# Rebalancing prompt attention: 32 units in the opening pipeline, two interleaved units per sample step

A Trainium2 kernel in raw Bass, reviewed for correctness before it was run.

## The reference

~~~python
import math
import jax, jax.numpy as jnp
from jax import lax
import numpy as np
D_MODEL = 1024
BATCH = 1
SEQ = 512
DEPTH = 1
DEC_BATCH = 8
DEC_SEQ = 8
PAST_LEN = 2048
PAGE_SIZE = 128
HEAD_DIM = 64
MIX_WIDTH = D_MODEL
WIDTH_A = MIX_WIDTH // 2
WIDTH_B = MIX_WIDTH - WIDTH_A
N_HEADS_A = WIDTH_A // HEAD_DIM
N_HEADS_B = WIDTH_B // (2 * HEAD_DIM)
DILATED_CFG = ((128, 1), (512, 4), (2048, 16))
WIN_MAX = 2048
D_FF = 256 * math.ceil(8 * D_MODEL / 3 / 256)
CONV_W = 3
ROPE_THETA = 10000.0
Q_BLOCK = 128
EPS = 1e-5
DEEPNORM_ALPHA = (2 * DEPTH) ** 0.25
DEEPNORM_BETA = (8 * DEPTH) ** -0.25
kernel_name = 'dilated_diffattn_convffn_hybrid_step'
def layer_norm(x, g, b):
    xf = x.astype(jnp.float32)
    mu = jnp.mean(xf, -1, keepdims=True)
    var = jnp.mean(jnp.square(xf - mu), -1, keepdims=True)
    return ((xf - mu) * lax.rsqrt(var + EPS)).astype(x.dtype) * g + b
def rms_norm(x, g):
    xf = x.astype(jnp.float32)
    return (xf * lax.rsqrt(jnp.mean(jnp.square(xf), -1, keepdims=True) + EPS)).astype(x.dtype) * g
def rope(x, pos):
    half = HEAD_DIM // 2
    inv = 1.0 / (ROPE_THETA ** (jnp.arange(half, dtype=jnp.float32) / half))
    ang = pos.astype(jnp.float32)[:, None] * inv[None, :]
    shape = (pos.shape[0],) + (1,) * (x.ndim - 3) + (half,)
    cos = jnp.cos(ang).reshape(shape)
    sin = jnp.sin(ang).reshape(shape)
    xf = x.astype(jnp.float32)
    x1, x2 = xf[..., :half], xf[..., half:]
    return jnp.concatenate([x1 * cos - x2 * sin, x2 * cos + x1 * sin], -1).astype(x.dtype)
def dilated_mix(q, k, v, q_idx):
    outs, lses = [], []
    for window, dil in DILATED_CFG:
        offs = dil * jnp.arange(window // dil + 1, dtype=jnp.int32)
        idx = q_idx[:, None] - offs[None, :]
        valid = idx >= 0
        idx = jnp.maximum(idx, 0)
        kg = jnp.take(k, idx, axis=1)
        vg = jnp.take(v, idx, axis=1)
        s = jnp.einsum('bqhd,bqkhd->bhqk', q, kg).astype(jnp.float32)
        s = jnp.where(valid[None, None], s, -jnp.inf)
        lse = jax.nn.logsumexp(s, axis=-1)
        p = jnp.exp(s - lse[..., None]).astype(v.dtype)
        outs.append(jnp.einsum('bhqk,bqkhd->bqhd', p, vg))
        lses.append(lse)
    w = jax.nn.softmax(jnp.stack(lses, 0), axis=0).astype(q.dtype)
    return jnp.einsum('ibhq,ibqhd->bqhd', w, jnp.stack(outs, 0))
def dilated_prompt(q, k, v):
    B, S, H, dh = q.shape
    starts = jnp.arange(S // Q_BLOCK, dtype=jnp.int32) * Q_BLOCK
    def blk(s0):
        qb = lax.dynamic_slice_in_dim(q, s0, Q_BLOCK, axis=1)
        return dilated_mix(qb, k, v, s0 + jnp.arange(Q_BLOCK, dtype=jnp.int32))
    o = lax.map(blk, starts)
    return jnp.moveaxis(o, 0, 1).reshape(B, S, H, dh)
def diff_core(q, k, v, mask, lam):
    s = jnp.einsum('bqhcd,bkhcd->bhcqk', q, k).astype(jnp.float32)
    s = jnp.where(mask, s, -jnp.inf)
    p = jax.nn.softmax(s, axis=-1)
    a = (p[:, :, 0] - lam * p[:, :, 1]).astype(v.dtype)
    return jnp.einsum('bhqk,bkhe->bqhe', a, v)
def diff_prompt(q, k, v, lam):
    B, S = q.shape[:2]
    kpos = jnp.arange(S, dtype=jnp.int32)
    starts = jnp.arange(S // Q_BLOCK, dtype=jnp.int32) * Q_BLOCK
    def blk(s0):
        qb = lax.dynamic_slice_in_dim(q, s0, Q_BLOCK, axis=1)
        qpos = s0 + jnp.arange(Q_BLOCK, dtype=jnp.int32)
        return diff_core(qb, k, v, kpos[None, :] <= qpos[:, None], lam)
    o = lax.map(blk, starts)
    return jnp.moveaxis(o, 0, 1).reshape(B, S, N_HEADS_B, 2 * HEAD_DIM)
def layer(x, c, pos, conv_buf, attend_a, attend_b, lam, lam_init, w_ada, b_ada, w_in, w_o,
          subln_g, ln1_g, ln1_b, w_up, b_up, w_conv, b_conv, w_down, b_down, ln2_g, ln2_b):
    B, S, _ = x.shape
    mod = (jax.nn.silu(c) @ w_ada + b_ada).reshape(B, 6, 1, D_MODEL)
    shift1, scale1, gate1, shift2, scale2, gate2 = [mod[:, i] for i in range(6)]
    h = x * (1 + scale1) + shift1
    proj = h @ w_in
    qa, ka, va, qb, kb, vb = jnp.split(
        proj, [WIDTH_A, 2 * WIDTH_A, 3 * WIDTH_A, 3 * WIDTH_A + WIDTH_B, 3 * WIDTH_A + 2 * WIDTH_B], axis=-1)
    qa = rope(qa.reshape(B, S, N_HEADS_A, HEAD_DIM), pos) * HEAD_DIM ** -0.5
    ka = rope(ka.reshape(B, S, N_HEADS_A, HEAD_DIM), pos)
    va = va.reshape(B, S, N_HEADS_A, HEAD_DIM)
    qb = rope(qb.reshape(B, S, N_HEADS_B, 2, HEAD_DIM), pos) * HEAD_DIM ** -0.5
    kb = rope(kb.reshape(B, S, N_HEADS_B, 2, HEAD_DIM), pos)
    vb = vb.reshape(B, S, N_HEADS_B, 2 * HEAD_DIM)
    oa, win_state = attend_a(qa, ka, va)
    ob = rms_norm(attend_b(qb, kb, vb, lam), subln_g) * (1.0 - lam_init)
    mixed = jnp.concatenate([oa.reshape(B, S, WIDTH_A), ob.reshape(B, S, WIDTH_B)], -1) @ w_o
    x = layer_norm(DEEPNORM_ALPHA * x + gate1 * mixed, ln1_g, ln1_b)
    h = x * (1 + scale2) + shift2
    u = h @ w_up + b_up
    ext = jnp.concatenate([conv_buf.astype(u.dtype), u], 1)
    uc = b_conv + sum(ext[:, j:j + S] * w_conv[j] for j in range(CONV_W))
    a, g = jnp.split(uc, 2, axis=-1)
    y = (jax.nn.gelu(a, approximate=False) * g) @ w_down + b_down
    x = layer_norm(DEEPNORM_ALPHA * x + gate2 * y, ln2_g, ln2_b)
    kv_rows = (kb.reshape(B, S, N_HEADS_B, 2 * HEAD_DIM), vb)
    return x, win_state, kv_rows, ext[:, S:]
def setup_inputs(seed: int = 0) -> dict:
    key = jax.random.key(seed)
    ks = jax.random.split(key, 32)
    f32 = jnp.float32
    n_pages = PAST_LEN // PAGE_SIZE
    n_used = DEC_BATCH * n_pages
    n_pool = n_used + n_used // 4
    win_len = min(WIN_MAX, PAST_LEN)
    def nrm(k, shape, scale=1.0):
        return jax.random.normal(k, shape, f32) * scale
    col = jnp.arange(3 * MIX_WIDTH)
    is_v = ((col >= 2 * WIDTH_A) & (col < 3 * WIDTH_A)) | (col >= 3 * WIDTH_A + 2 * WIDTH_B)
    w_in = nrm(ks[12], (DEPTH, D_MODEL, 3 * MIX_WIDTH), D_MODEL ** -0.5) * jnp.where(is_v, DEEPNORM_BETA, 1.0)
    page_table = jax.random.permutation(ks[9], n_pool)[:n_used].reshape(DEC_BATCH, n_pages).astype(jnp.int32)
    return {
        'x_prompt': nrm(ks[0], (BATCH, SEQ, D_MODEL)),
        'x_sample': nrm(ks[1], (DEC_BATCH, DEC_SEQ, D_MODEL)),
        'cache_win_k': nrm(ks[2], (DEPTH, DEC_BATCH, win_len, N_HEADS_A, HEAD_DIM)),
        'cache_win_v': nrm(ks[3], (DEPTH, DEC_BATCH, win_len, N_HEADS_A, HEAD_DIM)),
        'cache_k': nrm(ks[4], (DEPTH, n_pool, PAGE_SIZE, N_HEADS_B, 2 * HEAD_DIM)),
        'cache_v': nrm(ks[5], (DEPTH, n_pool, PAGE_SIZE, N_HEADS_B, 2 * HEAD_DIM)),
        'state_conv': nrm(ks[6], (DEPTH, DEC_BATCH, CONV_W - 1, 2 * D_FF)),
        'page_table': page_table,
        'c_prompt': nrm(ks[7], (BATCH, D_MODEL)),
        'c_sample': nrm(ks[8], (DEC_BATCH, D_MODEL)),
        'w_ada': nrm(ks[10], (DEPTH, D_MODEL, 6 * D_MODEL), D_MODEL ** -0.5),
        'b_ada': nrm(ks[11], (DEPTH, 6 * D_MODEL), 0.02),
        'w_in': w_in,
        'w_o': nrm(ks[13], (DEPTH, MIX_WIDTH, D_MODEL), MIX_WIDTH ** -0.5 * DEEPNORM_BETA),
        'lambda_q1': nrm(ks[14], (DEPTH, HEAD_DIM), 0.1),
        'lambda_k1': nrm(ks[15], (DEPTH, HEAD_DIM), 0.1),
        'lambda_q2': nrm(ks[16], (DEPTH, HEAD_DIM), 0.1),
        'lambda_k2': nrm(ks[17], (DEPTH, HEAD_DIM), 0.1),
        'subln_g': 1.0 + nrm(ks[18], (DEPTH, 2 * HEAD_DIM), 0.02),
        'ln1_g': 1.0 + nrm(ks[19], (DEPTH, D_MODEL), 0.02),
        'ln1_b': nrm(ks[20], (DEPTH, D_MODEL), 0.02),
        'w_up': nrm(ks[21], (DEPTH, D_MODEL, 2 * D_FF), D_MODEL ** -0.5),
        'b_up': nrm(ks[22], (DEPTH, 2 * D_FF), 0.02),
        'w_conv': nrm(ks[23], (DEPTH, CONV_W, 2 * D_FF), CONV_W ** -0.5),
        'b_conv': nrm(ks[24], (DEPTH, 2 * D_FF), 0.02),
        'w_down': nrm(ks[25], (DEPTH, D_FF, D_MODEL), D_FF ** -0.5 * DEEPNORM_BETA),
        'b_down': nrm(ks[26], (DEPTH, D_MODEL), 0.02),
        'ln2_g': 1.0 + nrm(ks[27], (DEPTH, D_MODEL), 0.02),
        'ln2_b': nrm(ks[28], (DEPTH, D_MODEL), 0.02),
    }
def reference(x_prompt, x_sample, cache_win_k, cache_win_v, cache_k, cache_v, state_conv, page_table,
              c_prompt, c_sample, w_ada, b_ada, w_in, w_o, lambda_q1, lambda_k1, lambda_q2, lambda_k2,
              subln_g, ln1_g, ln1_b, w_up, b_up, w_conv, b_conv, w_down, b_down, ln2_g, ln2_b):
    f32 = jnp.float32
    B, S, _ = x_prompt.shape
    DB, DS, _ = x_sample.shape
    P = page_table.shape[1] * cache_k.shape[2]
    pos_p = jnp.arange(S, dtype=jnp.int32)
    pos_s = P + jnp.arange(DS, dtype=jnp.int32)
    lp = min(WIN_MAX, S)
    hp, hs = x_prompt, x_sample
    wkp_l, wvp_l, wks_l, wvs_l, kp_l, vp_l, ks_l, vs_l, cp_l, cs_l = ([] for _ in range(10))
    for l in range(DEPTH):
        lam_init = 0.8 - 0.6 * math.exp(-0.3 * l)
        lam = (jnp.exp(jnp.sum(lambda_q1[l].astype(f32) * lambda_k1[l].astype(f32)))
               - jnp.exp(jnp.sum(lambda_q2[l].astype(f32) * lambda_k2[l].astype(f32))) + lam_init)
        wts = (w_ada[l], b_ada[l], w_in[l], w_o[l], subln_g[l], ln1_g[l], ln1_b[l], w_up[l], b_up[l],
               w_conv[l], b_conv[l], w_down[l], b_down[l], ln2_g[l], ln2_b[l])
        def attend_a_prompt(q, k, v):
            return dilated_prompt(q, k, v), (k[:, S - lp:], v[:, S - lp:])
        hp, (wkp, wvp), (kp, vp), cp = layer(
            hp, c_prompt, pos_p, jnp.zeros((B, CONV_W - 1, 2 * D_FF), hp.dtype),
            attend_a_prompt, diff_prompt, lam, lam_init, *wts)
        cwk, cwv = cache_win_k[l], cache_win_v[l]
        ck, cv = cache_k[l], cache_v[l]
        def attend_a_sample(q, k, v):
            L = cwk.shape[1]
            kk = jnp.concatenate([cwk.astype(k.dtype), k], 1)
            vv = jnp.concatenate([cwv.astype(v.dtype), v], 1)
            o = dilated_mix(q, kk, vv, L + jnp.arange(DS, dtype=jnp.int32))
            return o, (kk[:, DS:], vv[:, DS:])
        def attend_b_sample(q, k, v, lam_):
            pk = ck[page_table].reshape(DB, P, N_HEADS_B, 2, HEAD_DIM).astype(k.dtype)
            pv = cv[page_table].reshape(DB, P, N_HEADS_B, 2 * HEAD_DIM).astype(v.dtype)
            kk = jnp.concatenate([pk, k], 1)
            vv = jnp.concatenate([pv, v], 1)
            j = jnp.arange(P + DS, dtype=jnp.int32)
            s = jnp.arange(DS, dtype=jnp.int32)
            mask = (j[None, :] < P) | ((j[None, :] - P) <= s[:, None])
            return diff_core(q, kk, vv, mask, lam_)
        hs, (wks, wvs), (ksn, vsn), cs = layer(
            hs, c_sample, pos_s, state_conv[l], attend_a_sample, attend_b_sample, lam, lam_init, *wts)
        wkp_l.append(wkp); wvp_l.append(wvp); wks_l.append(wks); wvs_l.append(wvs)
        kp_l.append(kp); vp_l.append(vp); ks_l.append(ksn); vs_l.append(vsn)
        cp_l.append(cp); cs_l.append(cs)
    return (hp, hs,
            jnp.stack(wkp_l, 0), jnp.stack(wvp_l, 0), jnp.stack(wks_l, 0), jnp.stack(wvs_l, 0),
            jnp.stack(kp_l, 0), jnp.stack(vp_l, 0), jnp.stack(ks_l, 0), jnp.stack(vs_l, 0),
            jnp.stack(cp_l, 0), jnp.stack(cs_l, 0))
_drawn_inputs = setup_inputs
def setup_inputs(seed=0):
    import zlib
    import numpy as np
    out = dict(_drawn_inputs(seed))
    spreads = {}
    factors = {'lambda_q1': 200.0,
     'lambda_k1': 3.403,
     'subln_g': 69.967,
     'ln1_g': 2.741,
     'ln1_b': 2.845,
     'b_up': 3.754,
     'b_conv': 8.0,
     'b_down': 18.325,
     'ln2_g': 29.978,
     'ln2_b': 26.356}
    for name, (base, spread) in spreads.items():
        noise = np.random.default_rng([zlib.crc32(name.encode()), seed]).standard_normal(out[name].shape)
        drawn = base * np.exp(spread * noise) if base else spread * noise
        out[name] = __import__('jax').numpy.asarray(drawn.astype(out[name].dtype))
    for name, factor in factors.items():
        out[name] = (out[name] * factor).astype(out[name].dtype)
    return out
~~~

## The kernel before

This version passed the check below.

Parts that the change does not touch are left out, as marked.

~~~python
from contextlib import ExitStack
import concourse.bass as bass
from concourse import mybir
P = 128
F32 = mybir.dt.float32
F32R = mybir.dt.float32r
I32 = mybir.dt.int32
ALU = mybir.AluOpType
ACT = mybir.ActivationFunctionType
AX_X = mybir.AxisListType.X
D = 1024
KT_D = D // P
SEQ = 512
TP = SEQ // P
DB, DS = 8, 8
NS = DB * DS
NT = SEQ + NS
HALF_NT = NT // 2
PAST = 2048
PAGE = 128
N_PAGES = PAST // PAGE
WID = 512
MAPS = 8
DFF = 2816
FT = DFF // P
CH = 512
N_SLOTS = 4
SLOT = KT_D * CH
NEG = 3.0e38
BIG = 1.0e30
EPS = 1e-5
ALPHA = 2.0 ** 0.25
LAM_INIT = 0.2
C = 1 + DB
A_TILES = 10
B_TILES = N_PAGES
CHUNKS = [("ada", i) for i in range(4)] + [("in", i) for i in range(6)] \
    + [("o", i) for i in range(2)] + [("up", i) for i in range(11)] + [("down", i) for i in range(6)]
SLOT_OF = [0, 1, 2, 3] + [0, 1] * 3 + [i % 2 for i in range(19)]
CHUNK_AT = {c: i for i, c in enumerate(CHUNKS)}
# ... lines 41 to 44 left out
FIRST_LATE = CHUNK_AT[("o", 0)]
PIECES = [(n, k) for n in range(FIRST_LATE, len(CHUNKS)) for k in range(0, 6 if CHUNKS[n] in (("down", 2), ("down", 5)) else 8, 2)]
LATE_UNIT = {4: 3, 5: 6, 6: 10, 7: 13, 8: 16, 9: 20, 10: 23, 11: 26}
COPY_UNIT = {1: (0, "k"), 4: (0, "v"), 8: (1, "k"), 11: (1, "v"), 14: (2, "k"), 18: (2, "v"), 21: (3, "k"), 24: (3, "v")}
# ... lines 49 to 53 left out
def build(nc, a, o, spill):
    ctx = ExitStack()
    with ctx:
        def sb(name, shape, dt=F32):
            return ctx.enter_context(nc.sbuf_tensor(name, shape, dt))
        def sem(name):
            return ctx.enter_context(nc.semaphore(name))
        wide = [ctx.enter_context(nc.psum_tensor(f"wide{i}", [P, 1024], F32)) for i in range(4)]
# ... lines 62 to 64 left out
        with ExitStack() as once:
            ring, x_sb, ht, room = (once.enter_context(nc.sbuf_tensor(name, shape, F32)) for name, shape in shared)
# ... lines 67 to 131 left out
        NK, NV = 3, 4
# ... lines 133 to 172 left out
        NG_BUF = 6
# ... lines 174 to 269 left out
        up_u = sem("up_taken")
        up_c0 = sem("conv_started")
        up_x = sem("ext_ready")
        up_cv = sem("conv_done")
        up_ge = sem("gelu_done")
        up_gt = sem("gated")
        halo = sem("halo_zeroed")
        us_mm = sem("last_rows_transposed")
        us_a = sem("last_rows_copied")
        dn_mm = sem("down_product")
        dn_d = sem("down_taken")
        y_out = sem("y_ready")
        stored = sem("stored")
        conv_st = [sem(f"conv_state_stored_{i}") for i in range(2)]
        x_back = sem("x_reloaded")
        spilled = sem("x1_spilled")
        spilled_last = sem("x1_last_tile_spilled")
        up0_high = sem("up0_high")
        up0_dve, up0_pool = sem("up0_rest_dve"), sem("up0_rest_pool")
        x1_back = sem("x1_reloaded")
        win_high = sem("w_in_high")
        win_pool = sem("w_in_rest_pool")
        win_dve = sem("w_in_rest_dve")
        win_free = sem("w_in_slice_used")
        wl_high = sem("late_weights_high")
        wl_rest = sem("late_weights_rest")
        wo_high = sem("w_o_high")
        ht_hi = sem("ht_high")
        ht_rest = sem("ht_rest_dve")
        ht_rest_p = sem("ht_rest_pool")
        mt_rest = sem("mt_rest")
        mt_hi = sem("mixed_high")
        g_split = sem("gated_split")
        g_used = sem("gated_used")
        n2_var, n2_rt, n2_fac = sem("norm2_variance"), sem("norm2_root"), sem("norm2_factors")
        n2_scaled, n2_w = sem("norm2_scaled"), sem("norm2_weighted")
        y_last = sem("y_sample_ready")
        st_done = sem("sample_tile_of_h2")
        copied = sem("window_copied")
        pb_s, pb_min, pb_exp = sem("pb_scores"), sem("pb_masked"), sem("pb_exp")
        pb_t, pb_pt, pb_pv, pb_o = sem("pb_transposed"), sem("pb_pt_copied"), sem("pb_pv"), sem("pb_out_taken")
        sa_ph = sem("sa_pt_copied_act")
        mt_a = sem("mixed_taken_act")
        block = ctx.enter_context(nc.Block())
        WO_TILES = [0, 1, TP, 2, 3]
        st_after = {1: [0, 1], 2: [2, 3], **{j: [j + 1] for j in range(3, 10)}}
        units = [(s, t) for s in range(6) for t in range(TP + 1)]
        rope_units = [n for n, (s, t) in enumerate(units) if s in (0, 1, 3, 4)]
        v_units = [n for n, (s, t) in enumerate(units) if s in (2, 5)]
        tr_units = [n for n in rope_units if not (units[n][0] in (1, 4) and units[n][1] == TP)]
        pa = [(0, n, qb) for n in range(8) for qb in range(4)] \
            + [(1, 2 * h + c, qb) for h in range(4) for qb in range(4) for c in range(2)]
        NU = 16
        pb = pa[NU:]
        PER = len(pb) // (2 * DB)
        sa = [(m, b) for b in range(DB) for m in range(2)]
        groups = {0: [4, 4, 2], 1: [4, 4, 4, 4]}
        NG = [sum(len(groups[m]) for m, b in sa[:w]) for w in range(17)]
        def d_units(n):
            return sum(k in rope_units for k in range(n + 1))
        def a_units(n):
            return sum(k in v_units for k in range(n + 1))
        last_t, last_store, n_stored = [], [], [0] * 4
        user = [None] * 4
        for r, n in enumerate(rope_units):
            sec, t = units[n]
            last_t.append(None if user[r % 4] is None else tr_units.index(user[r % 4]) + 1)
            last_store.append(n_stored[r % 4])
            if not (sec in (1, 4) and t == TP):
                user[r % 4] = n
                n_stored[r % 4] += sec in (1, 4)
        def ht_high_count(phase, k):
            return 9 * phase + (6 if k is None else k + 1 if k < 5 else k + 2)
        def up_bank(k):
            return wide[k % 3][:, :].rearrange("p (h t) -> p h t", h=2)[:, :, 0:HALF_NT]
        def slot_count(n):
            return 16 * sum(2 if CHUNKS[i][0] == "up" else 1 for i in range(n + 1) if SLOT_OF[i] == SLOT_OF[n])
        def k_count(m, w, g):
            G = NG[w] + g
            return 64 * (G // NK + 1)
        def v_count(m, w, g):
            G = NG[w] + g
            return 64 * (G // NV + 1)
        flat_k = {0: a["cache_win_k"][0], 1: a["cache_k"][0]}
        flat_v = {0: a["cache_win_v"][0], 1: a["cache_v"][0]}
        def values_by_act(w, g):
            return sa[w][0] == 1 and g >= 2
        def load_key_tail(eng, w):
            G = NG[w] + 2
            ks = G % NK
            if G >= NK:
                eng.wait_ge(kg_t, G - NK + 1)
            win_k = flat_k[0][sa[w][1]].rearrange("(g r) h d -> g r (h d)", r=16)
            for i in range(4):
                eng.dma_start(kraw[ks][32 * i:32 * i + 32, 0:2, :], win_k[96:128, 8 + i:16:4, :]).then_inc(kg_in[ks], 16)
        def load_new_keys(eng, w):
            m, b = sa[w]
            eng.dma_start(kn[0:DS, :], k_s[DS * b:DS * b + DS, m, :]).then_inc(kn_in, 16)
        def load_new_values(eng, w):
            m, b = sa[w]
            eng.dma_start(vn[0:DS, :], v_s[DS * b:DS * b + DS, m, :]).then_inc(vn_in, 16)
        def page_numbers(eng, b, g):
            at = N_PAGES * b + 4 * g
            _, numbers = nc.values_load_multi_w_load_instructions(pages[0:1, at:at + 4], engines=[eng.engine],
                                                                  min_val=0, max_val=a["cache_k"].shape[1] - 1)
            return numbers
        def load_values(eng, w, g):
            m, b = sa[w]
            win_v = flat_v[0][b].rearrange("(g r) h d -> g r (h d)", r=16)
            G = NG[w] + g
# ... lines 380 to 396 left out
        def _(sp):
# ... lines 398 to 501 left out
            def load_keys(w, g):
                m, b = sa[w]
                G = NG[w] + g
# ... lines 505 to 684 left out
        def _(act):
# ... lines 686 to 746 left out
            load_new_values(act, 0)
            for u, (m, n, qb) in enumerate(pa[:NU]):
                act.wait_ge(pa_min, u + 1)
                if u >= 2:
                    act.wait_ge(pa_t, u - 1)
                w = P * (qb + 1)
                nc.scalar.activation(p_b[:, u % 2, 0:w], s_m[:, u % 2, 0:w], ACT.Exp, bias=mn[:, u:u + 1], scale=-1.0,
                                     accum_out=rs[:, u:u + 1]).then_inc(pa_exp, 1)
            act.wait_ge(pa_pv, NU)
            def probs_b(y):
                u = NU + y
                act.wait_ge(pb_min, y + 1)
                if y >= 2:
                    act.wait_ge(pb_t, y - 1)
                w = P * (pb[y][2] + 1)
                nc.scalar.activation(p_b[:, y % 2, 0:w], s_m[:, y % 2, 0:w], ACT.Exp, bias=mn[:, u:u + 1], scale=-1.0,
                                     accum_out=rs[:, u:u + 1]).then_inc(pb_exp, 1)
            def copy_b(y):
                act.wait_ge(pb_t, y + 1)
                if y >= 2:
                    act.wait_ge(pb_pv, y - 1)
                w = P * (pb[y][2] + 1)
                nc.scalar.activation(pt_b[:, y % 2, 0:w], bk(6)[:, 0:w], ACT.Copy).then_inc(pb_pt, 1)
            def take_out(w):
                act.wait_ge(sa_pv, w + 1)
                nc.scalar.activation(o_s[:, w, :], bk(4)[:, 0:P], ACT.Copy).then_inc(sa_o, 1)
            act.wait_ge(tail_zero, 1)
            for w, (m, b) in enumerate(sa):
                n = 32 * sum(groups[m])
                act.wait_ge(sa_min, w + 1)
                for h in range(2):
                    if w >= 1:
                        act.wait_ge(sa_t, 2 * (w - 1) + h + 1)
                    src = sm_s[:, h, 0:n] if m == 0 else bk(h)[:, 0:n]
                    whole = P * (n // P)
                    tiled = p_s[:, h, 0:whole].rearrange("p (u m t) -> p u t m", m=32, t=4)
                    nc.scalar.activation(tiled, src[:, 0:whole].rearrange("p (u t m) -> p u t m", t=4, m=32), ACT.Exp,
                                         bias=blk_o[:, h:h + 1], scale=-1.0, accum_out=rs_s[:, h, w:w + 1])
                    if n > whole:
                        rest = p_tail[:, h, :].rearrange("p (m t) -> p t m", t=4)[:, 0:2, :]
                        nc.scalar.activation(rest, src[:, whole:n].rearrange("p (t m) -> p t m", m=32), ACT.Exp, bias=blk_o[:, h:h + 1], scale=-1.0,
                                             accum_out=rs_x[:, h, w:w + 1])
                    nc.scalar.activation(p_s[:, h, n:n + 32], sm_n[:, h, :], ACT.Exp, bias=blk_o[:, h:h + 1], scale=-1.0,
                                         accum_out=rs_n[:, h, w:w + 1]).then_inc(sa_exp, 1)
                if w + 1 < len(sa) and sa[w + 1][0] == 0:
                    load_key_tail(act, w + 1)
                if w:
                    probs_b(PER * w - 1)
                    copy_b(PER * w - 2)
                    take_out(w - 1)
                if values_by_act(w, 2):
                    load_values(act, w, 2)
                probs_b(PER * w)
                if w:
                    copy_b(PER * w - 1)
                act.wait_ge(sa_t, 2 * w + 2)
                if w >= 1:
                    act.wait_ge(sa_pv, w)
                full = P * len(groups[m])
                nc.scalar.activation(pt_s[:, 1, 0:full], bk(3)[:, 0:full], ACT.Copy).then_inc(sa_ph, 1)
                if values_by_act(w, 3):
                    load_values(act, w, 3)
                probs_b(PER * w + 1)
                copy_b(PER * w)
            probs_b(len(pb) - 1)
            copy_b(len(pb) - 2)
            take_out(len(sa) - 1)
            copy_b(len(pb) - 1)
            act.wait_ge(rms_sq, 1)
            nc.scalar.activation(rms[:, 1, :], rms[:, 0, :], ACT.Sqrt).then_inc(rms_rt, 1)
            def high_of_wo(q):
                n, k = PIECES[q]
                act.wait_ge(w_in_slot[SLOT_OF[n]], slot_count(n))
                nc.scalar.activation(pair_of(n, slice(k, k + 2))[0], slot(SLOT_OF[n])[:, k:k + 2, :], ACT.Copy).then_inc(wo_high, 1)
            for q in range(4):
                high_of_wo(q)
            for f in range(KT_D):
                act.wait_ge(mt_mm, f + 1)
                nc.scalar.activation(ht[:, f, 0:SEQ], bk(4 + (f + 1) % 4), ACT.Copy, scale=1.0 if f < 4 else g8[:, 0:1])\
                    .then_inc(mt_a, 1)
            for q in range(4, 8):
                high_of_wo(q)
            act.wait_ge(sa_q, 1)
            nc.scalar.activation(ob_q, ob_q, ACT.Sqrt).then_inc(sa_r, 1)
            act.wait_ge(mt_mm, 8)
            for j in range(8):
                act.wait_ge(gb_mm, j + 1)
                which, kind, half = j // 4, (j // 2) % 2, j % 2
                g = gate if which == 0 else gate2
                rows = P if kind == 0 else NS
                nc.scalar.activation(g[0:rows, kind, CH * half:CH * half + CH], bk(j % 2)[0:rows, :], ACT.Copy)\
                    .then_inc(gb_a, 1)
            for t in range(TP + 1):
                act.wait_ge(n_var, t + 1)
                nc.scalar.activation(mv[:, 2:3], mv[:, 1:2], ACT.Sqrt).then_inc(n_rt, 1)
            high_of_ht(1, h2_mm, h2_d, h2_a, 24, 32, lambda f: bk(f))
            act.wait_ge(halo, 1)
            for k in range(2 * FT):
                f = k // 2 + FT * (k % 2)
                act.wait_ge(up_mm, k + 1)
                if k >= 2:
                    act.wait_ge(up_x, k - 1)
                    act.wait_ge(up_cv, k - 1)
                pair = up_bank(k)
                nc.scalar.activation(u_b[:, k % 2, 2:2 + NT].rearrange("p (h t) -> p h t", h=2), pair, ACT.Identity,
                                     bias=vec_t[:, 0, 48 + f:49 + f]).then_inc(up_u, 1)
                act.wait_ge(up_u, k + 1)
                if k >= 2:
                    if k % 2 == 0:
                        act.wait_ge(up_ge, k // 2)
                    else:
                        act.wait_ge(up_gt, k // 2)
                nc.scalar.activation(cv[:, k % 2, :], u_b[:, k % 2, 2:2 + NT], ACT.Identity,
                                     bias=vec_t[:, 2, 44 + f:45 + f], scale=vec_t[:, 2, f:f + 1]).then_inc(up_c0, 1)
                if k % 2 == 1:
                    act.wait_ge(up_cv, k)
# ... lines 863 to 881 left out
        def _(dve):
# ... lines 883 to 1018 left out
            def turn_keys(w, g, tiles=None):
                m, b = sa[w]
                G = NG[w] + g
# ... lines 1022 to 1029 left out
            dve.wait_ge(tables, 16 * 8)
            for s in range(NU + 3):
                if s < NU:
                    m, n, qb = pa[s]
                    w = P * (qb + 1)
# ... lines 1035 to 1039 left out
                    nc.vector.tensor_tensor_reduce(out=s_m[:, s % 2, 0:w], in0=bk(s % 2)[:, 0:w],
                                                   in1=maskt[:, m, SEQ - w:SEQ], scale=1.0, scalar=NEG, op0=ALU.add,
                                                   op1=ALU.min, accum_out=mn[:, s:s + 1]).then_inc(pa_min, 1)
                if 0 <= (x := s - 2) < NU:
                    w = P * (pa[x][2] + 1)
                    dve.wait_ge(pa_t, x + 1)
                    if x >= 2:
                        dve.wait_ge(pa_pv, x - 1)
                    nc.vector.tensor_copy(pt_b[:, x % 2, 0:w], bk(2 + x % 2)[:, 0:w]).then_inc(pa_pt, 1)
                if 0 <= (x := s - 3) < NU:
                    m, n, qb = pa[x]
                    if x == 0:
# ... lines 1052 to 1056 left out
                    nc.vector.tensor_scalar(mixv[:, qb, 64 * n:64 * n + 64], bk(4 + x % 2)[:, 64 * (n % 2):64 * (n % 2) + 64],
                                            rcp[:, x:x + 1], None, ALU.mult).then_inc(pa_o, 1)
                if s == NU - 4:
                    dve.wait_ge(w_used, CHUNK_AT[("in", 5)] + 1)
                if s >= NU - 2:
                    i = s - (NU - 2)
                    if i < 4:
                        turn_keys(0, i // 2, (2 * (i % 2), 2 * (i % 2) + 1))
            def mask_b(y):
                w = P * (pb[y][2] + 1)
                dve.wait_ge(pb_s, y + 1)
                if y >= 2:
                    dve.wait_ge(pb_exp, y - 1)
                else:
                    dve.wait_ge(pa_exp, NU)
                nc.vector.tensor_tensor_reduce(out=s_m[:, y % 2, 0:w], in0=bk(5)[:, 0:w], in1=maskt[:, pb[y][0], SEQ - w:SEQ],
                                               scale=1.0, scalar=NEG, op0=ALU.add, op1=ALU.min,
                                               accum_out=mn[:, NU + y:NU + y + 1]).then_inc(pb_min, 1)
            def out_b(y):
                m, n, qb = pb[y]
                r = rcp[:, NU + y:NU + y + 1]
                dve.wait_ge(pb_exp, y + 1)
                then(nc.vector.reciprocal(r, rs[:, NU + y:NU + y + 1]))
                dve.wait_ge(pb_pv, y + 1)
                if m == 0:
                    nc.vector.tensor_scalar(mixv[:, qb, 64 * n:64 * n + 64], bk(7)[:, 64 * (n % 2):64 * (n % 2) + 64],
                                            r, None, ALU.mult).then_inc(pb_o, 1)
                elif n % 2 == 0:
                    nc.vector.tensor_scalar(o_1, bk(7)[:, 0:P], r, None, ALU.mult).then_inc(pb_o, 1)
                    dve.wait_ge(pb_o, y + 1)
                else:
                    then(nc.vector.tensor_scalar(r, r, lam_s[:, 5:6], None, ALU.mult))
                    mb = mixv[:, qb, WID + 64 * (n - 1):WID + 64 * (n + 1)]
                    nc.vector.scalar_tensor_tensor(out=mb, in0=bk(7)[:, 0:P], scalar=r, in1=o_1, op0=ALU.mult, op1=ALU.add)\
                        .then_inc(pb_o, 1)
                    dve.wait_ge(pb_o, y + 1)
                    at = 4 * qb + n // 2
                    then(nc.vector.tensor_tensor_reduce(out=sq_b, in0=mb, in1=mb, scale=1.0, scalar=0.0, op0=ALU.mult,
                                                        op1=ALU.add, accum_out=rms[:, 2, at:at + 1]))
            def turn_new(w):
                dve.wait_ge(kn_in, 16 * (w + 1))
                if w >= 1:
                    dve.wait_ge(sa_s, w)
                nc.vector.transpose(ktn[0:32, :, :], kn[0:32, :].rearrange("p (g d) -> p g d", d=32))\
                    .then_inc(kn_t, 1)
            for g in range(2, len(groups[0])):
                turn_keys(0, g)
            dve.wait_ge(new_zero, 3)
            turn_new(0)
            for w, (m, b) in enumerate(sa):
                n = 32 * sum(groups[m])
                dve.wait_ge(sa_s, w + 1)
                if w >= 1:
                    dve.wait_ge(sa_exp, 2 * w)
                for h in range(2):
                    if m == 0:
                        then(nc.vector.tensor_tensor_reduce(out=sm_s[:, h, 0:n], in0=bk(h)[:, 0:n], in1=smask[:, 0:n],
                                                            scale=1.0, scalar=NEG, op0=ALU.add, op1=ALU.min,
                                                            accum_out=blk[:, h:h + 1]))
                    else:
                        then(nc.vector.tensor_reduce(blk[:, h:h + 1], bk(h)[:, 0:n], AX_X, ALU.min))
                here = smask[:, 320 + 32 * m:352 + 32 * m]
                then(nc.vector.tensor_tensor(sm_n, bk(7)[:, 384:448].rearrange("p (h n) -> p h n", h=2),
                                             here[:, None, :].to_broadcast([P, 2, 32]), ALU.add))
                then(nc.vector.tensor_reduce(blk[:, 2:4], sm_n, AX_X, ALU.min))
                then(nc.vector.tensor_tensor(blk[:, 0:2], blk[:, 0:2], blk[:, 2:4], ALU.min))
                then(nc.vector.transpose(blk_t, blk))
                then(nc.vector.tensor_reduce(small[:, 176:184], blk_t.rearrange("p (i q) -> p q i", i=4), AX_X, ALU.min))
                then(nc.vector.tensor_copy(blk_r.rearrange("p (i q) -> p i q", i=4),
                                           small[:, 176:184][:, None, :].to_broadcast([P, 4, DS])))
                nc.vector.transpose(blk_o, blk_r).then_inc(sa_min, 1)
                last_g = len(groups[sa[w + 1][0]]) if w + 1 < len(sa) else 0
                if last_g:
                    turn_keys(w + 1, 0)
                if w:
                    mask_b(PER * w - 1)
                    out_b(PER * w - 3)
                if last_g:
                    turn_keys(w + 1, 1)
                mask_b(PER * w)
                if w:
                    out_b(PER * w - 2)
                full = P * len(groups[m])
                dve.wait_ge(sa_t, 2 * w + 1)
                if w >= 1:
                    dve.wait_ge(sa_pv, w)
                nc.vector.tensor_copy(pt_s[:, 0, 0:full], bk(2)[:, 0:full]).then_inc(sa_pt, 1)
                dve.wait_ge(sa_t, 2 * w + 2)
                nc.vector.tensor_copy(ptn[0:32, :, :], bk(4)[0:32, P:3 * P].rearrange("p (h c) -> p h c", h=2)).then_inc(sa_pt, 1)
                if last_g:
                    turn_keys(w + 1, 2)
                mask_b(PER * w + 1)
                if w:
                    out_b(PER * w - 1)
                if last_g == 4:
                    turn_keys(w + 1, 3)
                if last_g:
                    turn_new(w + 1)
            mask_b(len(pb) - 1)
            out_b(len(pb) - 3)
            out_b(len(pb) - 2)
            out_b(len(pb) - 1)
            nc.vector.tensor_scalar(rms[:, 0, :], rms[:, 2, :], 1.0 / P, EPS, ALU.mult, ALU.add).then_inc(rms_sq, 1)
            dve.wait_ge(sa_l, 1)
            then(nc.vector.reciprocal(l_s, bk(0)[:, 0:16]))
            then(nc.vector.tensor_scalar(lam_s[:, 6:7], diff_c[:, 1:2], lam_s[:, 5:6], diff_c[:, 0:1], ALU.mult, ALU.add))
            l_b = l_s.rearrange("p (b m) -> p b m", m=2)
            then(nc.vector.tensor_scalar(l_b[:, :, 1], l_b[:, :, 1], lam_s[:, 6:7], None, ALU.mult))
            dve.wait_ge(sa_o, 16)
            then(nc.vector.tensor_tensor(o_s, o_s, l_s[:, :, None].to_broadcast([P, 16, P]), ALU.mult))
            o_a = o_s.rearrange("p (b m) d -> p b m d", m=2)[:, :, 0, :]
            nc.vector.tensor_tensor(o_a, o_a, colmask[:, None, :].to_broadcast([P, DB, P]), ALU.mult).then_inc(sa_n, 1)
            dve.wait_ge(rms_rt, 1)
            then(nc.vector.reciprocal(rms[:, 2, :], rms[:, 1, :]))
            for t in range(TP):
                mb = mixv[:, t, WID:D].rearrange("p (h d) -> p h d", h=4)
                last = nc.vector.tensor_tensor(mb, mb, rms[:, 2, 4 * t:4 * t + 4][:, :, None].to_broadcast([P, 4, P]), ALU.mult)
            last.then_inc(rms_ok, 1)
            dve.wait_ge(pb_pv, len(pb))
            for g, at in enumerate((16, 40)):
                last = nc.vector.tensor_copy(gexp[:, 8 * g:8 * g + 8], mod_t[:, at:at + 8, 1:C][:, :, :, None]
                                             .to_broadcast([P, 8, DB, DS]))
            last.then_inc(mt_d, 1)
            def split_mixed(f):
                dve.wait_ge(mt_a, f + 1)
                high = mt_high_r[:, f, 0:SEQ]
                then(nc.vector.tensor_copy(high, ht[:, f, 0:SEQ]))
                nc.vector.tensor_tensor(ht_r[:, f, 0:SEQ], ht[:, f, 0:SEQ], high.bitcast(F32), ALU.subtract).then_inc(mt_rest, 1)
            dve.wait_ge(sa_x, 1)
            tok = lambda f: ht[:, f:f + 4, SEQ:NT].rearrange("p j (b q) -> p j b q", b=DB)
            bjq = lambda ap: ap.rearrange("p (b j q) -> p j b q", b=DB, j=4)
            jbq = lambda ap: ap.rearrange("p (j b q) -> p j b q", b=DB, j=4)
            dve.wait_ge(sa_pv, len(sa))
            nc.vector.tensor_copy(tok(0), bjq(bk(1)[:, 0:256])).then_inc(sa_fin, 1)
            then(nc.vector.tensor_copy(jbq(ob_t), bjq(bk(2)[:, 0:256])))
            nc.vector.tensor_tensor(ob_q, ob_t, ob_t, ALU.mult).then_inc(sa_n, 1)
            for f in range(4):
                split_mixed(f)
            dve.wait_ge(sa_sq, 1)
            nc.vector.tensor_scalar(ob_q, bk(3)[:, 0:256], 1.0 / P, EPS, ALU.mult, ALU.add).then_inc(sa_q, 1)
            for f in range(4, KT_D):
                split_mixed(f)
            dve.wait_ge(sa_r, 1)
            then(nc.vector.reciprocal(ob_r, ob_q))
            then(nc.vector.tensor_tensor(ob_t, ob_t, ob_r, ALU.mult))
            nc.vector.tensor_scalar(tok(4), jbq(ob_t), g8[:, 0:1], None, ALU.mult).then_inc(sa_fin, 1)
# ... lines 1203 to 1344 left out
        def _(pe):
# ... lines 1346 to 1479 left out
            def prompt_weigh(u, bank):
# ... lines 1481 to 1484 left out
                return last
            for s in range(NU + 3):
                if s < NU:
                    if s >= 2:
                        pe.wait_ge(pa_min, s - 1)
                    prompt_scores(s, bk(s % 2)).then_inc(pa_s, 1)
                if 0 <= (x := s - 2) < NU:
                    pe.wait_ge(pa_exp, x + 1)
                    if x >= 2:
                        pe.wait_ge(pa_pt, x - 1)
                    prompt_turn(x, bk(2 + x % 2)).then_inc(pa_t, 1)
                if 0 <= (x := s - 3) < NU:
                    pe.wait_ge(pa_pt, x + 1)
                    if x >= 2:
                        pe.wait_ge(pa_o, x - 1)
                    prompt_weigh(x, bk(4 + x % 2)).then_inc(pa_pv, 1)
            def scores_b(y):
                pe.wait_ge(pb_min, y)
                prompt_scores(NU + y, bk(5)).then_inc(pb_s, 1)
            def turn_b(y):
                pe.wait_ge(pb_exp, y + 1)
                if y:
                    pe.wait_ge(pb_pt, y)
                prompt_turn(NU + y, bk(6)).then_inc(pb_t, 1)
            def weigh_b(y):
                pe.wait_ge(pb_pt, y + 1)
                if y:
                    pe.wait_ge(pb_o, y)
                prompt_weigh(NU + y, bk(7)).then_inc(pb_pv, 1)
            def prompt_step(y):
                if y >= 2:
                    weigh_b(y - 2)
                if 1 <= y <= len(pb):
                    turn_b(y - 1)
                if y < len(pb):
                    scores_b(y)
            pe.wait_ge(pa_min, NU)
            pe.wait_ge(pa_pt, NU)
            pe.wait_ge(pa_o, NU)
            pe.wait_ge(ada_ok, 12)
            def score(w, h, bank, keys, at, nk):
                for d in range(2):
                    for nn in range(4):
                        g = 2 * (4 * h + nn) + d
                        last = nc.tensor.matmul(bank[32 * nn:32 * nn + 32, at:at + nk],
                                                qbd[:, w % 2, g].rearrange("p i q -> p (i q)"), keys[:, g, 0:nk],
                                                start=(d == 0), stop=(d == 1), skip_group_check=True)
                return last
            def score_group(w, g):
                m, b = sa[w]
                G = NG[w] + g
                if g == 0:
                    pe.wait_ge(q_bd, w + 1)
                    if w >= 1:
                        pe.wait_ge(sa_min, w)
                        pe.wait_ge(sa_exp, 2 * w)
                pe.wait_ge(kg_t, G + 1)
                score(w, 0, bk(0), ktg[:, G % NK], P * g, 32 * groups[m][g])
                score(w, 1, bk(1), ktg[:, G % NK], P * g, 32 * groups[m][g]).then_inc(sa_g, 1)
            def score_new(w):
                pe.wait_ge(kn_t, w + 1)
                if w >= 2:
                    pe.wait_ge(pb_o, PER * (w - 1))
                score(w, 0, bk(7), ktn, 384, 32)
                score(w, 1, bk(7), ktn, 416, 32).then_inc(sa_s, 1)
            def weigh_group(w, g):
                m, b = sa[w]
                G = NG[w] + g
                pe.wait_ge(vg_in[G % NV], v_count(m, w, g))
                for i in range(4):
                    for j in range(4):
                        at = P * g + 32 * i + 16 * (j % 2)
                        last = nc.tensor.matmul(bk(4)[32 * j:32 * j + 16, 0:P], pt_s[:, j // 2, at:at + 16],
                                                vg[G % NV][:, i, P * j:P * j + P], start=(g == 0 and i == 0),
                                                stop=False, skip_group_check=True)
                last.then_inc(sa_vg, 1)
            for g in range(len(groups[0])):
                score_group(0, g)
            score_new(0)
            for w, (m, b) in enumerate(sa):
                n = 32 * sum(groups[m])
                prompt_step(PER * w)
                for h in range(2):
                    pe.wait_ge(sa_exp, 2 * w + h + 1)
                    if w >= 1:
                        pe.wait_ge(sa_pt, 2 * w)
                        pe.wait_ge(sa_ph, w)
                    for u in range(len(groups[m])):
                        src = p_tail[:, h, :] if groups[m][u] == 2 else p_s[:, h, P * u:P * u + P]
                        nc.tensor.transpose(bk(2 + h)[:, P * u:P * u + P], src, perm[:, :])
                    if h == 0 and w:
                        pe.wait_ge(sa_o, w)
                    nc.tensor.transpose(bk(4)[0:32, P + P * h:2 * P + P * h], p_s[:, h, n:n + 32], perm[:, :]).then_inc(sa_t, 1)
                nxt = groups[sa[w + 1][0]] if w + 1 < len(sa) else []
                for g in range(len(nxt)):
                    score_group(w + 1, g)
                    if g == 1:
                        prompt_step(PER * w + 1)
                if nxt:
                    score_new(w + 1)
                else:
                    prompt_step(PER * w + 1)
                pe.wait_ge(sa_pt, 2 * w + 2)
                pe.wait_ge(sa_ph, w + 1)
                for g in range(len(groups[m])):
                    weigh_group(w, g)
                    if g == 1:
                        if nxt:
                            pe.wait_ge(sa_min, w + 2)
                        prompt_step(PER * w + 2)
                pe.wait_ge(vn_in, 16 * (w + 1))
                for j in range(4):
                    at = 16 * (j % 2)
                    last = nc.tensor.matmul(bk(4)[32 * j:32 * j + 16, 0:P], ptn[0:DS, j // 2, at:at + 16],
                                            vn[0:DS, P * j:P * j + P], start=False, stop=True, skip_group_check=True)
                last.then_inc(sa_pv, 1)
            prompt_step(len(pb))
            prompt_step(len(pb) + 1)
            pe.wait_ge(sa_exp, 32)
            for h in range(2):
                nc.tensor.matmul(bk(0)[:, 0:16], sums[:, h, :], rs_s[:, h, :], start=(h == 0), stop=False)
                nc.tensor.matmul(bk(0)[:, 0:16], sums[:, h, :], rs_x[:, h, :], start=False, stop=False)
                last = nc.tensor.matmul(bk(0)[:, 0:16], sums[:, h, :], rs_n[:, h, :], start=False, stop=(h == 1))
            last.then_inc(sa_l, 1)
            def turn_mixed(f):
                if f >= 4:
                    pe.wait_ge(mt_a, f - 3)
                for t in range(TP):
                    last = nc.tensor.transpose(bk(4 + (f + 1) % 4)[:, P * t:P * t + P], mixv[:, t, P * f:P * f + P], ident[:, :])
                last.then_inc(mt_mm, 1)
            pe.wait_ge(sa_o, len(sa))
            pe.wait_ge(sa_pt, 2 * len(sa))
            pe.wait_ge(pb_pt, len(pb))
            pe.wait_ge(pb_o, len(pb))
            for f in range(4):
                turn_mixed(f)
            pe.wait_ge(sa_n, 1)
            pe.wait_ge(sa_ph, len(sa))
            for w, (m, b) in enumerate(sa):
                last = nc.tensor.matmul(bk(1 + m)[:, 32 * b:32 * b + 32], o_s[:, w, :], pick[:, :], start=True, stop=True)
            last.then_inc(sa_x, 1)
            pe.wait_ge(rms_ok, 1)
            for f in range(4, KT_D):
                turn_mixed(f)
            pe.wait_ge(sa_n, 2)
            nc.tensor.matmul(bk(3)[:, 0:256], ones[:, :], ob_q, start=True, stop=True).then_inc(sa_sq, 1)
            def spread_gates():
                pe.wait_ge(mt_d, 1)
                pe.wait_ge(sa_fin, 1)
                for j in range(8):
                    which, kind, half = j // 4, (j // 2) % 2, j % 2
                    rows = P if kind == 0 else NS
                    if j >= 2:
                        pe.wait_ge(gb_a, j - 1)
                    for c in range(4):
                        f = 4 * half + c
                        col = mod_t[:, (16, 40)[which] + f, 0:1].to_broadcast([P, P]) if kind == 0 else \
                            gexp[:, 8 * which + f].rearrange("p b s -> p (b s)")
                        last = nc.tensor.matmul(bk(j % 2)[0:rows, P * c:P * c + P], col, ident[:, :], start=True, stop=True)
                    last.then_inc(gb_mm, 1)
            pe.wait_ge(mt_a, KT_D)
            for j in range(2 * (TP + 1)):
# ... lines 1647 to 1816 left out
_OUTS = [("yp", (1, SEQ, D)), ("ys", (DB, DS, D)),
# ... lines 1818 to 1822 left out
def kernel(**inputs):
# ... lines 1824 to 1828 left out
    for name, value in {**inputs, **constants()}.items():
        value = _np.ascontiguousarray(value)
        arrays[f"in_{name}"] = value
        ins[name] = nc.dram_tensor(f"in_{name}", value.shape, mybir.dt.from_np(value.dtype), kind="ExternalInput").ap()
    for name, shape in _OUTS:
        outs[name] = nc.dram_tensor(f"out_{name}", shape, F32, kind="ExternalOutput").ap()
    spill = nc.dram_tensor("x1_spill", (NT, D), F32).ap()
# ... lines 1836 to 1839 left out
~~~

## The change

The 64 prompt attention units are split evenly. All 32 dilated units now run in the double-buffered opening loop, and the 32 differential units are interleaved with the 16 sample steps. Each sample step therefore carries two prompt units instead of three, so the third slot is removed from the ScalarE, VectorE and TensorE programs. The wait that protects bank 7 before the new-key scores is moved to the new count.

~~~diff
--- before.py
+++ after.py
@@ -318,9 +318,9 @@
         v_units = [n for n, (s, t) in enumerate(units) if s in (2, 5)]
         tr_units = [n for n in rope_units if not (units[n][0] in (1, 4) and units[n][1] == TP)]
         pa = [(0, n, qb) for n in range(8) for qb in range(4)] \
             + [(1, 2 * h + c, qb) for h in range(4) for qb in range(4) for c in range(2)]
-        NU = 16
+        NU = 32
         pb = pa[NU:]
         PER = len(pb) // (2 * DB)
         sa = [(m, b) for b in range(DB) for m in range(2)]
         groups = {0: [4, 4, 2], 1: [4, 4, 4, 4]}
@@ -805,10 +805,8 @@
                 full = P * len(groups[m])
                 nc.scalar.activation(pt_s[:, 1, 0:full], bk(3)[:, 0:full], ACT.Copy).then_inc(sa_ph, 1)
                 if values_by_act(w, 3):
                     load_values(act, w, 3)
-                probs_b(PER * w + 1)
-                copy_b(PER * w)
             probs_b(len(pb) - 1)
             copy_b(len(pb) - 2)
             take_out(len(sa) - 1)
             copy_b(len(pb) - 1)
@@ -1144,11 +1142,8 @@
                 dve.wait_ge(sa_t, 2 * w + 2)
                 nc.vector.tensor_copy(ptn[0:32, :, :], bk(4)[0:32, P:3 * P].rearrange("p (h c) -> p h c", h=2)).then_inc(sa_pt, 1)
                 if last_g:
                     turn_keys(w + 1, 2)
-                mask_b(PER * w + 1)
-                if w:
-                    out_b(PER * w - 1)
                 if last_g == 4:
                     turn_keys(w + 1, 3)
                 if last_g:
                     turn_new(w + 1)
@@ -1543,9 +1538,9 @@
                 score(w, 1, bk(1), ktg[:, G % NK], P * g, 32 * groups[m][g]).then_inc(sa_g, 1)
             def score_new(w):
                 pe.wait_ge(kn_t, w + 1)
                 if w >= 2:
-                    pe.wait_ge(pb_o, PER * (w - 1))
+                    pe.wait_ge(pb_o, PER * (w - 1) - 1)
                 score(w, 0, bk(7), ktn, 384, 32)
                 score(w, 1, bk(7), ktn, 416, 32).then_inc(sa_s, 1)
             def weigh_group(w, g):
                 m, b = sa[w]
@@ -1577,22 +1572,18 @@
                     nc.tensor.transpose(bk(4)[0:32, P + P * h:2 * P + P * h], p_s[:, h, n:n + 32], perm[:, :]).then_inc(sa_t, 1)
                 nxt = groups[sa[w + 1][0]] if w + 1 < len(sa) else []
                 for g in range(len(nxt)):
                     score_group(w + 1, g)
-                    if g == 1:
-                        prompt_step(PER * w + 1)
                 if nxt:
                     score_new(w + 1)
-                else:
-                    prompt_step(PER * w + 1)
                 pe.wait_ge(sa_pt, 2 * w + 2)
                 pe.wait_ge(sa_ph, w + 1)
                 for g in range(len(groups[m])):
                     weigh_group(w, g)
                     if g == 1:
                         if nxt:
                             pe.wait_ge(sa_min, w + 2)
-                        prompt_step(PER * w + 2)
+                        prompt_step(PER * w + 1)
                 pe.wait_ge(vn_in, 16 * (w + 1))
                 for j in range(4):
                     at = 16 * (j % 2)
                     last = nc.tensor.matmul(bk(4)[32 * j:32 * j + 16, 0:P], ptn[0:DS, j // 2, at:at + 16],
~~~

## The check

The check is the build for the chip, then a run in the instruction-level simulator with its race detector on. The run must end, and the outputs must be finite and agree with the reference within bounds. The ways it can end:

A. it passes
B. a data race: two accesses to the same memory (SBUF, PSUM or DRAM) that nothing orders, a PSUM bank conflict among them
C. a semaphore race: a wait that different increments can meet, or an increment or clear that is not ordered with a wait and can change what the wait sees
D. deadlock or hang: instructions wait on each other for ever, whether the build finds the cycle, the simulator stops, or the run times out
E. NaN or inf turns up in an output or on the way
F. wrong values: finite, but they differ from the reference by more than the check allows
G. a read of memory that was never written or still holds another tile's data, or an access out of bounds
H. the build refuses the kernel: no space, an operand or instruction that the hardware rules do not allow, or a check of the builder such as low-precision accumulation
I. the chip stops the program with an error

## The review, before the run

**Counts.** `pa` has 64 units. With `NU = 32`, `len(pb)` is 32 and `PER = 32 // 16 = 2`. Every unit in `pa[:32]` has m=0, which matches the opening loop's only output form. The sizes needed for `mn`, `rs` and `rcp` stay at 64 columns.

**PE coverage.** `prompt_step(2w)` and `prompt_step(2w+1)` run for w=0..15, then steps 32 and 33. Scores, turns and weighs each cover 0..31 once. Safe.

**ACT coverage.** `probs_b` runs 0, then (1,2), and so on to (29,30), then 31. `copy_b` runs (0,1) to (28,29), then 30 and 31. Safe.

**DVE masks.** `mask_b` runs 0, then (1,2) to (29,30), then 31. Safe.

**DVE outputs: the least trusted place.** The loop keeps `out_b(PER * w - 3)` under `if w:`.
- With PER=3, w=1 gave unit 0. With PER=2, w=1 gives `out_b(-1)`.
- The calls are then -1, 0, 1, 2, ..., 27, 28, and 29..31 after the loop. That is 33 calls for 32 units.
- Nothing in `out_b` rejects a negative index, and Python accepts it. `pb[-1]` is (1, 7, 3), and `rcp` and `rs` use column 31.

**What `out_b(-1)` does.**
- `wait_ge(pb_exp, 0)` and `wait_ge(pb_pv, 0)` pass at once.
- The odd branch reads `bk(7)[:, 0:P]` and `o_1` before any differential unit has produced them, and writes `mixv[:, 3, 896:1024]`.
- The following `dve.wait_ge(pb_o, y + 1)` is a wait for 0. The `tensor_tensor_reduce` that reads `mb` is therefore not ordered after the `scalar_tensor_tensor` that writes it. The Trainium skill's VectorE page says a same-engine read after write needs a semaphore.

**Bank 7 at w=1.**
- PE's `weigh_b(0)`, in `prompt_step(2)`, writes `bk(7)[:, 0:P]`.
- It waits for `pb_pt >= 1`. That comes from ACT's `copy_b(0)`, which follows `probs_b(1)`, which follows `mask_b(1)`.
- `out_b(-1)` stands after `mask_b(1)` on DVE, so nothing in that chain covers its read. `weigh_b(0)` has no `pb_o` wait. The DVE read and the PE write of one bank are unordered.

**Later trips.** `pb_o` is one too high from then on.
- `weigh_b(y)` waits for `pb_o >= y`, which `out_b(y-2)` now satisfies instead of `out_b(y-1)`. At the start of step w, `weigh_b(2w-2)` can overwrite bank 7 while `out_b(2w-3)` reads it.
- The self-wait `pb_o >= y + 1` is already true before unit y's own increment. Each odd unit's write of `mb` and its square-sum read stay unordered.

**Values.** `out_b(31)` later rewrites the same `mixv` block and `rms` column, so the stray unit need not reach an output. `o_1` may be untouched memory. Its allocation is not shown.

**`score_new`.** It waits for `PER * (w - 1) - 1`, the right count for 2w-3 outputs if there were no stray one. The `kn_t` wait also places it after the previous DVE step. The `sa_min, w + 2` wait still precedes `prompt_step(2w+1)`, so `weigh_b(2w-1)` cannot overtake the `sm_n` read.

**Deadlock.** Tracing step w finds no cycle.
- `scores_b(2w)` needs `mask_b(2w-1)`, whose scores came in PE step w-1.
- `weigh_b(2w-2)` needs `copy_b(2w-2)`, which comes after `probs_b(2w-1)`.
- `out_b(2w-2)` needs `weigh_b(2w-2)`, at the start of PE step w.
- `turn_new(w+1)` follows all of these.

The extra increment only releases waits early. DVE alone increments `pb_o` in the code shown.

**Opening loop.** `turn_keys` and the `w_used` wait are relative to `NU`. Parity buffering in banks 0–5 is unchanged by the larger count.

Chances: A 4%, B 72%, C 3%, D 3%, E 8%, F 4%, G 5%, H 1%, I 0%.

Forecast: B.

## The result

The version read memory that it had not written, or went out of bounds.

~~~text
RuntimeError: Attempt to read data for psum tensor wide3 (id: 4) accessed memory that's partially uninitialized
~~~

## The repair

A later version passed the same check. Against the failing version:

~~~diff
--- before.py
+++ after.py
@@ -1122,19 +1122,20 @@
                 then(nc.vector.tensor_reduce(small[:, 176:184], blk_t.rearrange("p (i q) -> p q i", i=4), AX_X, ALU.min))
                 then(nc.vector.tensor_copy(blk_r.rearrange("p (i q) -> p i q", i=4),
                                            small[:, 176:184][:, None, :].to_broadcast([P, 4, DS])))
                 nc.vector.transpose(blk_o, blk_r).then_inc(sa_min, 1)
                 last_g = len(groups[sa[w + 1][0]]) if w + 1 < len(sa) else 0
                 if last_g:
                     turn_keys(w + 1, 0)
                 if w:
                     mask_b(PER * w - 1)
-                    out_b(PER * w - 3)
+                    if w >= 2:
+                        out_b(PER * w - 3)
                 if last_g:
                     turn_keys(w + 1, 1)
                 mask_b(PER * w)
                 if w:
                     out_b(PER * w - 2)
                 full = P * len(groups[m])
                 dve.wait_ge(sa_t, 2 * w + 1)
                 if w >= 1:
                     dve.wait_ge(sa_pv, w)
~~~

## Why

**The fault.** `PER` fell from 3 to 2, but VectorE's sample loop kept `out_b(PER * w - 3)` under a bare `if w:`.

With `PER` = 3, trip w=1 called `out_b(0)`. With `PER` = 2 it calls `out_b(-1)`, a unit that does not exist.

Nothing rejects -1:
- `pb[-1]` is the last unit, (1, 7, 3), so the odd-`n` differential branch runs.
- `NU + y` is 31, a valid column of `rs` and `rcp`.
- `dve.wait_ge(pb_exp, y + 1)` and `dve.wait_ge(pb_pv, y + 1)` become waits for 0 and hold nothing back.

**How the message comes about.** The branch reaches `scalar_tensor_tensor(out=mb, in0=bk(7)[:, 0:P], scalar=r, in1=o_1, ...)`.

In the attention code shown, until `turn_mixed` runs after the sample steps, columns 0 to 127 of bank 7 are written only by `weigh_b`. `score_new` writes columns 384 to 447.

The first write, `weigh_b(0)`, sits in `prompt_step(2)`, at TensorE's trip w=1. It needs `pb_pt` at 1 from ScalarE's `copy_b(0)`. That stands after `probs_b(1)`, which waits for VectorE's `mask_b(1)`.

VectorE issues `mask_b(1)` and then `out_b(-1)`. Past the mask it has only two small `[P, 1]` operations before the read. The other path still has an exponential, a copy and the product to run. So the read comes before the first product, and the simulator refuses a read of `wide3` that is "partially uninitialized".

**The repair.** The guard `if w >= 2:` before `out_b(PER * w - 3)` removes the call. Trip 1 now takes only `out_b(0)`. Trips 2 to 15 take units 1 to 28 in pairs, and the three calls after the loop take 29 to 31. That is 32 calls for 32 units.

This is a cure and does not merely silence the check. The stray call also raised `pb_o` once, so every later count was one too high. `pe.wait_ge(pb_o, y)` in `weigh_b` and the self-waits `dve.wait_ge(pb_o, y + 1)` were released one unit early. Without the stray call, `out_b(y)` again brings `pb_o` to y+1.

The rest of the change stands unaltered in the passing version. The new wait `pb_o >= PER * (w - 1) - 1`, that is 2w-3, is right: when `score_new(w)` runs in trip w-1, the last product issued is unit 2w-4.

**Not settled.** The definition of `bk` is left out; that bank 7 lies in `wide3` is read from the eight banks in four `wide` tensors. "Partially" may mean that an earlier stage wrote some of these columns. The same instruction reads `o_1`, whose history is not shown. Whether the race detector would also have reported the early `pb_o` releases is not known, since the run stopped first.

## On a chip

A chip would not refuse the read: it would use whatever bank 7 and `o_1` held, and `out_b(31)` later rewrites the same `mixv` block and `rms` column, so that value alone need not reach an output (from the code). The extra `pb_o` increment can still do harm, because TensorE could write bank 7 while VectorE reads it; the Trainium skill's PSUM page says such an overlap raises a collision error and mostly gives the reader wrong data. None of this was run on a chip.

## The review in hindsight

The review found the cause exactly: `out_b(-1)` at w=1, the two waits for 0, and the extra `pb_o` count. It then chose B at 72% and gave G only 5%.

The step that went wrong is under "Bank 7 at w=1": "The DVE read and the PE write of one bank are unordered." That is true, but the review stopped there and assumed that the missing order is what the check would meet first. It had already written that the branch reads `bk(7)[:, 0:P]` "before any differential unit has produced them", and it considered untouched memory only for `o_1`.

The write in question, `weigh_b(0)`, is the first attention product into those columns. It also lies behind `probs_b(1)` and `copy_b(0)`, which start only after `mask_b(1)`, while VectorE goes almost straight from that mask to the read. Here the unordered read comes ahead of that product, so it reads partly unwritten memory, and the simulator stops at it. That much could be worked out from the code shown, apart from what earlier stages had left in the bank.

## What to carry to other kernels

When a per-trip constant such as a units-per-step count changes, recompute the first and last index of every call that subtracts from it, on each engine, and recheck the guard that kept the first trip from going below zero. In Python a unit of -1 picks the last list entry, a column index with an offset added can stay valid, and a wait for y + 1 becomes a wait for 0, so the kernel can still build. Count the calls against the units: one extra call also shifts its semaphore for the rest of the loop. If a stray read runs ahead of the first write to its buffer, expect the simulator to report uninitialized memory, even where a race exists too.
